# A change to a kernel

A Trainium2 kernel in Tile. Each change is traced through the code before it is run; then its result is given, and at the end why.

## The inputs

From the reference program:

~~~python
D_MODEL = 1024
BATCH = 1
SEQ = 1024
DEPTH = 2
GRID_W = 64
CTX_LEN = 256
HEAD_DIM = 64
ATTN_SCALE = HEAD_DIM ** -0.5
CONV_A_CH = D_MODEL // 2
CONV_A_WIDTH = 31
CONV_B_CH = D_MODEL // 2
CONV_B_WIDTH = 3
CONV_SPLITS = [CONV_A_CH, 2 * CONV_A_CH, 2 * CONV_A_CH + CONV_B_CH, 2 * CONV_A_CH + 2 * CONV_B_CH]
CONV_IN_COLS = 2 * CONV_A_CH + 3 * CONV_B_CH
CONV_OUT_ROWS = CONV_A_CH + CONV_B_CH
GQA_Q_HEADS = (D_MODEL // 2) // HEAD_DIM
GQA_KV_HEADS = GQA_Q_HEADS // 4
NA_HEADS = (D_MODEL // 2) // HEAD_DIM
NA_WIN_ROWS = 8
NA_WIN_COLS = 16
Q_BLOCK = 128
ROPE_THETA = 10000.0
ROPE_AXIS_DIM = HEAD_DIM // 2
Q_COLS_C = GQA_Q_HEADS * HEAD_DIM
KV_COLS_C = GQA_KV_HEADS * HEAD_DIM
COLS_D = NA_HEADS * HEAD_DIM
ATTN_SPLITS = [Q_COLS_C, Q_COLS_C + KV_COLS_C, Q_COLS_C + 2 * KV_COLS_C,
               Q_COLS_C + 2 * KV_COLS_C + COLS_D, Q_COLS_C + 2 * KV_COLS_C + 2 * COLS_D]
ATTN_IN_COLS = Q_COLS_C + 2 * KV_COLS_C + 3 * COLS_D
N_GROUPS = 4
~~~

The reference program's inputs, by name, type and shape:

~~~text
x: float32 [1, 1024, 1024]
c: float32 [1, 1024]
ctx: float32 [1, 256, 1024]
c_ctx: float32 [1024]
ada_w: float32 [2, 1024, 6144]
ada_b: float32 [2, 6144]
ln1_g: float32 [2, 1024]
ln1_b: float32 [2, 1024]
ln2_g: float32 [2, 1024]
ln2_b: float32 [2, 1024]
conv_w_in: float32 [1, 1024, 2560]
conv_w_out: float32 [1, 1024, 1024]
conv_a_dw_w: float32 [1, 31, 512]
conv_a_dw_b: float32 [1, 512]
conv_a_ln_g: float32 [1, 512]
conv_a_ln_b: float32 [1, 512]
conv_b_dw_w: float32 [1, 3, 512]
attn_w_in: float32 [1, 1024, 2304]
attn_w_out: float32 [1, 1024, 1024]
q_norm_g: float32 [1, 64]
k_norm_g: float32 [1, 64]
na_rel_bias: float32 [1, 8, 15, 31]
router_w1: float32 [2, 1024, 4]
router_b1: float32 [2, 4]
router_w2: float32 [2, 1024, 32]
router_b2: float32 [2, 32]
expert_w_gate: float32 [2, 32, 1024, 512]
expert_w_up: float32 [2, 32, 1024, 512]
expert_w_down: float32 [2, 32, 512, 1024]
~~~

## The kernel

This version passes the check below. Parts that the changes do not touch are left out, as marked.

~~~python
from contextlib import ExitStack
import numpy as np
import concourse.bass as bass
import concourse.tile as tile
from concourse import mybir
F32 = mybir.dt.float32
F32R = mybir.dt.float32r
BF = mybir.dt.bfloat16
I32 = mybir.dt.int32
AF = mybir.ActivationFunctionType
OP = mybir.AluOpType
AX = mybir.AxisListType
ET = mybir.EngineType
PS = bass.MemoryType.PSUM
DR = bass.MemoryType.DRAM
D = 1024
NL, NC = 1024, 256
NT = NL + NC
E = 32
ALPHA = 4.0 ** 0.25
LN_EPS = 1e-5
RMS_EPS = 1e-6
SCALE = 64 ** -0.5
NEG = -1e30
class Ctx:
    def __init__(self, nc, tc):
        self.nc, self.tc, self.bufs, self.sfx = nc, tc, {}, ""
    def buf(self, name, shape, dt, n=2, ps=False):
        if self.sfx and name in ("sel", "gf", "gi_i", "xg", "xT"):
            name, n = name + self.sfx, {"xT": 2, "gf": 2}.get(name, 1)
        if name not in self.bufs:
            pool = self.mps if ps else self.mp
            self.bufs[name] = [0, [pool.tile(list(shape), dt, name=f"{name}{i}") for i in range(n)]]
        b = self.bufs[name]
        b[0] += 1
        return b[1][b[0] % len(b[1])]
    def piece(self):
        t = self.ring[self.ring_i % len(self.ring)]
        self.ring_i += 1
        return t
NFIRST = 2
HEAVY, LIGHT = 7, 3
def step_of_rank():
    steps = list(range(NFIRST))
    rest = list(range(NFIRST, E))
    heavy, light = rest[:HEAVY], rest[HEAVY:]
    order = []
    for h in heavy:
        order += light[:LIGHT] + [h]
        light = light[LIGHT:]
    order = steps + order + light
    inv = [0] * E
    for i, r in enumerate(order):
        inv[r] = i
    return inv
def consts(K):
    nc, p = K.nc, K.cp
    K.iota_f = p.tile([128, 128], F32, name="iota_f")
    nc.gpsimd.iota(K.iota_f, pattern=[[1, 128]], base=0, channel_multiplier=0, allow_small_or_imprecise_dtypes=True)
    jp = p.tile([128, 128], F32, name="jp")
    nc.gpsimd.iota(jp, pattern=[[1, 128]], base=0, channel_multiplier=-1, allow_small_or_imprecise_dtypes=True)
    K.ident = p.tile([128, 128], F32, name="ident")
    nc.vector.tensor_scalar(K.ident, jp, 0.0, None, op0=OP.is_equal)
    K.before = p.tile([128, 128], BF, name="before")
    nc.vector.tensor_scalar(K.before, jp, 0.0, None, op0=OP.is_gt)
    K.ones_b = p.tile([128, 128], BF, name="ones_b")
    nc.vector.memset(K.ones_b, 1.0)
    K.onesf = p.tile([128, 64], F32, name="onesf")
    nc.vector.memset(K.onesf, 1.0)
    K.mean5 = p.tile([128, 128], F32, name="mean5")
    nc.vector.memset(K.mean5, 1.0 / 512.0)
    K.eps = p.tile([128, 2], F32, name="eps")
    nc.vector.memset(K.eps[:, 0:1], LN_EPS)
    nc.vector.memset(K.eps[:, 1:2], RMS_EPS)
    K.pcol = p.tile([128, 1], F32, name="pcol")
    nc.gpsimd.iota(K.pcol, pattern=[[1, 1]], base=0, channel_multiplier=1, allow_small_or_imprecise_dtypes=True)
    K.qcol = p.tile([128, 1], F32, name="qcol")
    K.hcol = p.tile([128, 1], F32, name="hcol")
    for q in range(4):
        nc.vector.memset(K.qcol[32 * q:32 * q + 32], float(q))
        nc.vector.memset(K.hcol[32 * q:32 * q + 32], float(q // 2))
    K.rep = {}
    for r in (2, 4):
        v = p.tile([128, r, 128 // r], BF, name=f"rep{r}")
        for q in range(r):
            nc.vector.tensor_scalar(v[:, q], jp[:, 0:128 // r], 0.0, None, op0=OP.is_equal)
        K.rep[r] = v.rearrange("p r n -> p (r n)")
    K.thr = p.tile([128, 9], F32, name="thr")
    nc.gpsimd.iota(K.thr, pattern=[[128, 9]], base=128, channel_multiplier=0, allow_small_or_imprecise_dtypes=True)
    K.R = p.tile([128, 10, E, 4], BF, name="R")
    nc.vector.memset(K.R, 1.0)
    nc.vector.tensor_copy(K.R[:, :, :, 0], K.pcol[:, :, None].to_broadcast([128, 10, E]))
    for t in range(10):
        nc.vector.memset(K.R[:, t, :, 1], float(t))
    K.dcol = p.tile([128, 1], F32, name="dcol")
    K.order = p.tile([128, E], F32, name="order")
    for r, i in enumerate(step_of_rank()):
        nc.vector.memset(K.order[:, r:r + 1], float(i))
    K.bonus = p.tile([128, E], F32, name="bonus")
    nc.vector.tensor_scalar(K.bonus, K.iota_f[:, 0:E], -1.0, float(E - 1), op0=OP.mult, op1=OP.add)
    for e in range(NFIRST):
        nc.vector.memset(K.bonus[:, e:e + 1], 1e6 * (NFIRST - e))
    K.posm = p.tile([128, 10, E], F32, name="posm")
    K.gates = p.tile([128, 10, 2], F32, name="gates")
    K.meta = p.tile([1, 4 * E], I32, name="meta")
    K.fcnt = p.tile([128, E], F32, name="fcnt")
def ada(K, l, third):
    nc, a = K.nc, K.a
    with K.tc.tile_pool(name="ada", bufs=1) as p, K.tc.tile_pool(name="adaps", bufs=1, space=PS) as pp:
        ab = p.tile([128, 512], F32, name="ab")
        for j in range(4):
            c0 = third * 2048 + j * 512
            nc.scalar.dma_start(ab[32 * j:32 * j + 32], a["adab"][l:l + 1, c0:c0 + 512].partition_broadcast(32))
        ps = pp.tile([128, 512], F32, name="adp")
        for i in range(4):
            w = K.piece()
            nc.sync.dma_start(w, a["adaw"][l, third, i])
            wv = w.rearrange("p (k n) -> p k n", k=2)
            for kk in range(2):
                k = 2 * i + kk
                for j in range(4):
                    nc.tensor.matmul(ps[32 * j:32 * j + 32], K.sT[:, k], wv[:, kk, 512 * j:512 * j + 512],
                                     start=(k == 0), stop=(k == 7))
        s = p.tile([128, 512], F32, name="ads")
        nc.vector.tensor_tensor(s, ps, ab, op=OP.add)
        if third == 0:
            pt = pp.tile([128, 4, 128], F32, name="adt")
            for i in range(4):
                nc.tensor.transpose(pt[:, i], s[:, 128 * i:128 * i + 128], K.ident)
            K.cols[l] = K.cp.tile([128, 4, 4, 2], F32, name=f"cols{l}")
            nc.vector.tensor_copy(K.cols[l], pt.rearrange("p i (j r) -> p i j r", j=4)[:, :, :, 0:2])
            nc.vector.tensor_scalar(K.cols[l][:, :, 2:4], K.cols[l][:, :, 2:4], 1.0, None, op0=OP.add)
        else:
            for m in range(2):
                for j in range(4):
                    c0 = third * 2048 + j * 512
                    nc.gpsimd.dma_start(K.adad[l, m:m + 1, c0:c0 + 512], s[32 * j + m:32 * j + m + 1])
def col(K, l, m, what, k):
    j, i = divmod(k, 4)
    return K.cols[l][:, i, 2 * what + j, m:m + 1]
def row_bc(K, pool, l, m, what, name):
    t = pool.tile([128, D], F32, name=name)
    K.nc.gpsimd.dma_start(t, K.adad[l, m:m + 1, what * D:what * D + D].partition_broadcast(128))
    return t
def ln_core(K, p, u, n):
    nc = K.nc
    st = p.tile([128, 2, 6], F32, name="ln_st")
    for i in range(2):
        nc.vector.bn_stats(st[:, i], u[:, 512 * i:512 * i + 512])
    mv = p.tile([128, 2], F32, name="ln_mv")
    nc.vector.bn_aggr(mv, st)
    r = p.tile([128, 2], F32, name="ln_r")
    nc.scalar.activation(r[:, 0:1], mv[:, 1:2], AF.Sqrt, bias=K.eps[:, 0:1])
    nc.vector.reciprocal(r[:, 0:1], r[:, 0:1])
    nc.vector.scalar_tensor_tensor(r[:, 1:2], mv[:, 0:1], -1.0, r[:, 0:1], op0=OP.mult, op1=OP.mult)
    nc.scalar.activation(n, u, AF.Identity, bias=r[:, 1:2], scale=r[:, 0:1])
class Post:
    def __init__(K_self, K, l, p, pp):
        s = K_self
        nc, a = K.nc, K.a
        s.K, s.l, s.p, s.pp = K, l, p, pp
        s.lg = p.tile([128, 10, 36], F32, name="lg", bufs=1)
        s.rw = p.tile([128, 8, 64], F32, name="rw", bufs=1)
        nc.scalar.dma_start(s.rw, a["rw"][l])
        s.rb = p.tile([128, 36], F32, name="rb", bufs=1)
        nc.scalar.dma_start(s.rb, a["rb"][l])
        s.g = p.tile([128, D], F32, name="ln1g", bufs=1)
        nc.scalar.dma_start(s.g, a["lnp"][l, 0:1].partition_broadcast(128))
        s.b = p.tile([128, D], F32, name="ln1b", bufs=1)
        nc.scalar.dma_start(s.b, a["lnp"][l, 1:2].partition_broadcast(128))
        s.m = None
    def cond(s, m):
        if s.m == m:
            return
        K, p, nc = s.K, s.p, s.K.nc
        s.m = m
        s.g1 = row_bc(K, p, s.l, m, 2, "g1")
        s.sh2 = row_bc(K, p, s.l, m, 3, "sh2")
        s.sc2 = row_bc(K, p, s.l, m, 4, "sc2")
        nc.vector.tensor_scalar(s.sc2, s.sc2, 1.0, None, op0=OP.add)
    def tile(s, t, y, x):
        K, p, pp, nc = s.K, s.p, s.pp, s.K.nc
        v = nc.vector
        u = p.tile([128, D], F32, name="u")
        for o in range(2):
            v.tensor_tensor(u[:, 512 * o:512 * o + 512], y[o], s.g1[:, 512 * o:512 * o + 512], op=OP.mult)
        v.scalar_tensor_tensor(u, x, ALPHA, u, op0=OP.mult, op1=OP.add)
        n = p.tile([128, D], F32, name="n")
        ln_core(K, p, u, n)
        v.tensor_tensor(n, n, s.g, op=OP.mult)
        v.tensor_tensor(n, n, s.b, op=OP.add)
        nc.scalar.dma_start(K.x1d[128 * t:128 * t + 128], n)
        h = p.tile([128, D], F32, name="h2")
        v.tensor_tensor(h, n, s.sc2, op=OP.mult)
        v.tensor_tensor(h, h, s.sh2, op=OP.add)
        nc.scalar.dma_start(K.h2d[128 * t:128 * t + 128], h)
        hT = p.tile([128, 8, 128], F32, name="h2T")
        for i in range(2):
            pt = pp.tile([128, 4, 128], F32, name="ptp")
            for k in range(4):
                c = 128 * (4 * i + k)
                nc.tensor.transpose(pt[:, k], h[:, c:c + 128], K.ident)
            nc.scalar.activation(hT[:, 4 * i:4 * i + 4], pt, AF.Copy)
        pl = pp.tile([128, 128], F32, name="pl")
        for k in range(8):
            nc.tensor.matmul(pl[0:64], s.rw[:, k], hT[:, k], start=(k == 0), stop=(k == 7))
        lt = p.tile([64, 128], F32, name="lt")
        v.tensor_copy(lt, pl[0:64])
        pq = pp.tile([128, 64], F32, name="pq")
        nc.tensor.transpose(pq, lt, K.ident[0:64, 0:64])
        v.tensor_tensor(s.lg[:, t], pq[:, 0:36], s.rb, op=OP.add)
PADA, PADB = 15, 1
LATA, CTXA, WA = 0, NL + 2 * PADA, NL + NC + 2 * PADA
LATB, CTXB, WB = 0, NL + 2 * PADB, NL + NC + 2 * PADB
CH = [(0, 512, 0), (512, 512, 0), (1024, 256, 1)]
def conv_layer(K):
    nc, tc, a = K.nc, K.tc, K.a
    v = nc.vector
    with ExitStack() as st:
        yp = st.enter_context(tc.tile_pool(name="yp", bufs=1))
        yT = yp.tile([128, 8, NT], F32, name="yT")
        with ExitStack() as s1:
            hp = s1.enter_context(tc.tile_pool(name="hp", bufs=1))
            wp = s1.enter_context(tc.tile_pool(name="cw", bufs=2))
            pp = s1.enter_context(tc.tile_pool(name="cps", bufs=1, space=PS))
            hT = hp.tile([128, 8, NT], F32, name="hT")
            for k in range(8):
                x = wp.tile([128, 1340], F32, name="pad", bufs=4)[:, :NT]
                nc.scalar.dma_start(x, a["xT"][:, k])
                for m, (c0, n) in enumerate(((0, NL), (NL, NC))):
                    v.tensor_scalar(hT[:, k, c0:c0 + n], x[:, c0:c0 + n], col(K, 0, m, 1, k), col(K, 0, m, 0, k),
                                    op0=OP.mult, op1=OP.add)
            small = {}
            for nm, n in (("dwa", 124), ("dba", 4), ("lga", 4), ("lba", 4), ("dwb", 12)):
                small[nm] = hp.tile([128, n], F32, name=nm)
                nc.scalar.dma_start(small[nm], a[nm])
            acc = hp.tile([128, 4, WA], F32, name="acc")
            def mm(ps, w, c, c0, n):
                for k in range(8):
                    nc.tensor.matmul(ps[:, :n], w[:, k, 128 * c:128 * c + 128], hT[:, k, c0:c0 + n],
                                     start=(k == 0), stop=(k == 7))
            for g in range(4):
# ... lines 243 to 246 left out
                pad = wp.tile([128, 1340], F32, name="pad", bufs=4)
# ... lines 248 to 250 left out
                for c0, n, m in CH:
                    pv = pp.tile([128, 512], F32, name="pv", bufs=2)
                    pg = pp.tile([128, 512], F32, name="pg", bufs=2)
                    mm(pg, w, 1, c0, n)
                    mm(pv, w, 0, c0, n)
                    sg = wp.tile([128, 512], F32, name="sg")
# ... lines 257 to 260 left out
                if g == 3:
# ... lines 262 to 264 left out
                    for d in range(1, 31):
                        tp = wp.tile([128, WA], F32, name="tap", bufs=1)
# ... lines 267 to 274 left out
            for g in range(4):
# ... lines 276 to 278 left out
                pad = wp.tile([128, 1340], F32, name="pad", bufs=4)
# ... lines 280 to 282 left out
                for c0, n, m in CH:
                    pv = pp.tile([128, 512], F32, name="pv", bufs=2)
                    pg = pp.tile([128, 512], F32, name="pg", bufs=2)
                    mm(pg, w, 1, c0, n)
                    mm(pv, w, 2, c0, n)
                    sg = wp.tile([128, 512], F32, name="sg")
# ... lines 289 to 291 left out
                cb = wp.tile([128, 1340], F32, name="pad", bufs=4)[:, :WB]
# ... lines 293 to 296 left out
                for c0, n, m in CH:
                    pv = pp.tile([128, 512], F32, name="pv", bufs=2)
# ... lines 299 to 301 left out
            for c0, n, m in CH:
                o = c0 if m == 0 else CTXA
                pm = pp.tile([128, 512], F32, name="pm")
                for g in range(4):
                    nc.tensor.matmul(pm[:, :n], K.mean5, acc[:, g, o:o + n], start=(g == 0), stop=(g == 3))
                pw = pp.tile([128, 512], F32, name="pw")
                for g in range(4):
                    v.tensor_tensor(acc[:, g, o:o + n], acc[:, g, o:o + n], pm[:, :n], op=OP.subtract)
                    sq = wp.tile([128, 512], F32, name="sg")
                    nc.scalar.activation(sq[:, :n], acc[:, g, o:o + n], AF.Square)
                    nc.tensor.matmul(pw[:, :n], K.mean5, sq[:, :n], start=(g == 0), stop=(g == 3))
                rs = wp.tile([128, 512], F32, name="rs")
# ... lines 314 to 327 left out
        p = st.enter_context(tc.tile_pool(name="post", bufs=2))
        pp = st.enter_context(tc.tile_pool(name="postps", bufs=1, space=PS))
# ... lines 330 to 332 left out
def mix_out(K, ps, yT, wo, T, xrow, pp, p):
    nc = K.nc
    for t in range(T):
        ps.cond(0 if t < 8 else 1)
        x = p.tile([128, D], F32, name="xres")
# ... lines 338 to 340 left out
        for o in range(2):
            y = pp.tile([128, 512], F32, name=f"py{o}", bufs=2)
# ... lines 343 to 346 left out
        ps.tile(t, ys, x)
def route(K, lg, T, p, pp):
# ... lines 349 to 353 left out
    def tl(shape, name, dt=F32):
        return p.tile(shape, dt, name="r_" + name, bufs=1)
# ... lines 356 to 366 left out
    v.tensor_tensor(x1, x1, K.iota_f[:, None, 0:4].to_broadcast([128, T, 4]), op=OP.add)
    gi = tl([128, T], "gi")
    v.tensor_reduce(gi, x1, axis=AX.X, op=OP.min)
    oh = tl([128, T, 4], "oh")
    v.tensor_tensor(oh, x1, gi[:, :, None].to_broadcast([128, T, 4]), op=OP.is_equal)
    pen = tl([128, T, 4], "pen")
    v.tensor_scalar(pen, oh, 1.0, 1e30, op0=OP.subtract, op1=OP.mult)
    lm = tl([128, T, E], "lm")
    g4 = "p t (g j) -> p t g j"
    v.tensor_tensor(lm.rearrange(g4, g=4), l2.rearrange(g4, g=4), oh[:, :, :, None].to_broadcast([128, T, 4, 8]),
                    op=OP.mult)
    v.tensor_tensor(lm.rearrange(g4, g=4), lm.rearrange(g4, g=4), pen[:, :, :, None].to_broadcast([128, T, 4, 8]),
                    op=OP.add)
    M = tl([128, T, E], "M", BF)
    hot, vals = [], []
    for k in range(2):
        mv = tl([128, T], f"mv{k}")
        v.tensor_reduce(mv, lm, axis=AX.X, op=OP.max)
        xi = tl([128, T, E], f"xi{k}")
        v.tensor_tensor(xi, lm, mv[:, :, None].to_broadcast([128, T, E]), op=OP.is_equal)
        v.scalar_tensor_tensor(xi, xi, -64.0, K.iota_f[:, None, 0:E].to_broadcast([128, T, E]), op0=OP.mult, op1=OP.add)
        mi = tl([128, T], f"mi{k}")
        v.tensor_reduce(mi, xi, axis=AX.X, op=OP.min)
        h = tl([128, T, E], f"h{k}")
        v.tensor_tensor(h, xi, mi[:, :, None].to_broadcast([128, T, E]), op=OP.is_equal)
        if k == 0:
            v.scalar_tensor_tensor(lm, h, -3e30, lm, op0=OP.mult, op1=OP.add)
        vals.append(mv)
        hot.append(h)
    v.tensor_tensor(M, hot[0], hot[1], op=OP.add)
    ps0 = pp.tile([128, T, E], F32, name="pl")
    for t in range(T):
        nc.tensor.matmul(ps0[:, 0], K.ones_b, M[:, t], start=(t == 0), stop=(t == T - 1))
    cnt0 = tl([128, E], "cnt0")
    v.tensor_copy(cnt0, ps0[:, 0])
    d = tl([128, T], "d")
    v.tensor_tensor(d, vals[1], vals[0], op=OP.subtract)
    nc.scalar.activation(d, d, AF.Exp)
    key = tl([128, E], "key")
    v.scalar_tensor_tensor(key, cnt0, 32.0, K.bonus, op0=OP.mult, op1=OP.add)
    big = tl([128, E, E], "big")
    v.tensor_tensor(big, key[:, None, :].to_broadcast([128, E, E]), key[:, :, None].to_broadcast([128, E, E]),
                    op=OP.is_gt)
    rank = tl([128, E], "rank")
    v.tensor_reduce(rank, big, axis=AX.X, op=OP.add)
    io = K.iota_f[:, 0:E]
    v.tensor_tensor(big, rank[:, :, None].to_broadcast([128, E, E]), io[:, None, :].to_broadcast([128, E, E]),
                    op=OP.is_equal)
    v.tensor_tensor(big, big, K.order[:, None, :].to_broadcast([128, E, E]), op=OP.mult)
    step = tl([128, E], "step")
    v.tensor_reduce(step, big, axis=AX.X, op=OP.add)
    stepb = step[:, None, :].to_broadcast([128, T, E])
    for k in range(2):
        v.tensor_tensor(hot[k], hot[k], stepb, op=OP.mult)
        mi = tl([128, T], f"mi{k}")
        v.tensor_reduce(mi, hot[k], axis=AX.X, op=OP.add)
        v.tensor_tensor(hot[k], io[:, None, :].to_broadcast([128, T, E]), mi[:, :, None].to_broadcast([128, T, E]),
                        op=OP.is_equal)
    v.tensor_tensor(M, hot[0], hot[1], op=OP.add)
    v.tensor_copy(K.R[:, :T, :, 2], hot[1])
    ps = pp.tile([128, T, E], F32, name="ptp")
    nc.tensor.matmul(ps, K.before, M, start=True, stop=True)
    ps2 = pp.tile([128, T, E], F32, name="pl")
    nc.tensor.matmul(ps2, K.ones_b, M, start=True, stop=True)
    run = tl([128, T + 1, E], "run")
    v.memset(run[:, 0], 0.0)
    for t in range(T):
        v.tensor_tensor(run[:, t + 1], run[:, t], ps2[:, t], op=OP.add)
    cnt = run[:, T]
    v.tensor_tensor(posm, run[:, :T], ps, op=OP.add)
    f9 = tl([128, E, 9], "f9")
    v.tensor_tensor(f9, cnt[:, :, None].to_broadcast([128, E, 9]), K.thr[:, None, :].to_broadcast([128, E, 9]),
                    op=OP.is_gt)
    nf = tl([128, E], "nf")
    v.tensor_reduce(nf, f9, axis=AX.X, op=OP.add)
    v.tensor_scalar(K.fcnt, nf, 128.0, None, op0=OP.mult)
    tail = tl([128, E], "tail")
    v.tensor_tensor(tail, cnt, K.fcnt, op=OP.subtract)
    v.tensor_tensor(posm, posm, K.fcnt[:, None, :].to_broadcast([128, T, E]), op=OP.subtract)
    off = tl([128, T, E], "off")
    v.tensor_scalar(off, M, 1.0, 1e5, op0=OP.subtract, op1=OP.mult)
    v.tensor_tensor(posm, posm, off, op=OP.add)
    mt = tl([128, 4, E], "mt")
    v.tensor_scalar(mt[:, 0], tail, 0.0, None, op0=OP.is_gt)
    v.scalar_tensor_tensor(mt[:, 1], tail, 32.0, mt[:, 0], op0=OP.is_gt, op1=OP.add)
    v.scalar_tensor_tensor(mt[:, 2], tail, 64.0, mt[:, 1], op0=OP.is_gt, op1=OP.add)
    v.tensor_scalar(mt[:, 1], nf, 0.0, 4.0, op0=OP.is_gt, op1=OP.mult)
    v.tensor_tensor(mt[:, 0], mt[:, 1], mt[:, 2], op=OP.max)
    v.tensor_tensor(big, step[:, None, :].to_broadcast([128, E, E]), io[:, :, None].to_broadcast([128, E, E]),
                    op=OP.is_equal)
    v.tensor_tensor(big, big, io[:, None, :].to_broadcast([128, E, E]), op=OP.mult)
    v.tensor_reduce(mt[:, 1], big, axis=AX.X, op=OP.add)
    v.tensor_copy(mt[:, 3], nf)
    v.tensor_copy(K.meta, mt[0:1].rearrange("p a e -> p (a e)"))
    g = tl([128, T], "g")
    v.tensor_scalar(g, d, 1.0, None, op0=OP.add)
    v.reciprocal(g, g)
    v.tensor_tensor(gates[:, :, 0], g, pg, op=OP.mult)
    v.tensor_tensor(g, g, d, op=OP.mult)
    v.tensor_tensor(gates[:, :, 1], g, pg, op=OP.mult)
def sel(K, e, T, b=None, dcol=None):
    v = K.nc.vector
    pos = K.posm[:, :T, e]
    if b is not None or dcol is not None:
        pb = K.buf("pb", [128, 10], F32, 2)
        if dcol is not None:
            v.tensor_scalar(pb[:, :T], pos, dcol, None, op0=OP.add)
        else:
            v.tensor_scalar(pb[:, :T], pos, K.fcnt[:, e:e + 1], -128.0 * b, op0=OP.add, op1=OP.add)
        pos = pb[:, :T]
    s = K.buf("sel", [128, 10, 128], BF, 4)
    v.tensor_tensor(s[:, :T], K.iota_f[:, None, :].to_broadcast([128, T, 128]),
                    pos[:, :, None].to_broadcast([128, T, 128]), op=OP.is_equal)
    return s
def gidx(K, s, e, T):
    ps = K.buf("ps_i", [128, 4], F32, 1, True)
    for t in range(T):
        K.nc.tensor.matmul(ps, s[:, t], K.R[:, t, e, :], start=(t == 0), stop=(t == T - 1))
    return ps
def gather(K, e, T, s):
    nc, v = K.nc, K.nc.vector
    ps = gidx(K, s, e, T)
    g = K.buf("gf", [128, 4], F32, 4)
    v.tensor_copy(g, ps)
    gi = K.buf("gi_i", [128, 1], I32, 3)
    v.scalar_tensor_tensor(gi, g[:, 1:2], 128.0, g[:, 0:1], op0=OP.mult, op1=OP.add)
    xg = K.buf("xg", [128, D], F32, 2)
    nc.gpsimd.indirect_dma_start(out=xg, out_offset=None, in_=K.h2d,
                                 in_offset=bass.IndirectOffsetOnAxis(ap=gi[:, :1], axis=0))
    return xg, g
def scat_idx(K, g, T, rep, qc):
    v = K.nc.vector
    a = K.buf("sa", [128, 3], F32, 2)
    si = K.buf("si", [128, 1], I32, 2)
    v.scalar_tensor_tensor(a[:, 0:1], g[:, 1:2], 128.0, g[:, 0:1], op0=OP.mult, op1=OP.add)
    v.scalar_tensor_tensor(a[:, 1:2], g[:, 2:3], float(128 * T), a[:, 0:1], op0=OP.mult, op1=OP.add)
    v.scalar_tensor_tensor(a[:, 2:3], g[:, 3:4], -8192.0, a[:, 1:2], op0=OP.mult, op1=OP.add)
    if rep == 1:
        v.tensor_scalar(si, a[:, 2:3], 8192.0, None, op0=OP.add)
    else:
        v.tensor_scalar(a[:, 0:1], a[:, 2:3], 8192.0, float(rep), op0=OP.add, op1=OP.mult)
        v.tensor_scalar(si, a[:, 0:1], qc, None, op0=OP.add)
    return si
def transp(K, xg):
    nc = K.nc
    pt = K.buf("pt", [128, 8, 128], F32, 1, True)
    for k in range(8):
        nc.tensor.transpose(pt[:, k], xg[:, 128 * k:128 * k + 128], K.ident)
    xT = K.buf("xT", [128, 8, 128], F32, 2)
    nc.scalar.activation(xT[:, 0:4], pt[:, 0:4], AF.Copy)
    nc.vector.tensor_copy(xT[:, 4:8], pt[:, 4:8])
    return xT
def scatter(K, y, si, T, rep):
    n = 2 * 128 * T
    dst = K.ysk[0:n] if rep == 1 else K.ysk[0:n].rearrange("n (r d) -> (n r) d", r=rep)
    K.nc.gpsimd.indirect_dma_start(out=dst, out_offset=bass.IndirectOffsetOnAxis(ap=si[:, :1], axis=0), in_=y,
                                   in_offset=None, bounds_check=n * rep - 1, oob_is_err=False)
def arm(K, cls, xT, w, g, T, fill=None, late=None):
    nc, v = K.nc, K.nc.vector
    if cls:
        nc.scalar.preload_act_table(AF.Silu)
    rep = {0: 0, 1: 4, 2: 2, 3: 1}[cls]
    if cls == 3:
        G = K.buf("psG", [128, 512], F32, 1, True)
        U = K.buf("psU", [128, 512], F32, 1, True)
        for o, out in enumerate((G, U)):
            for k in range(8):
                nc.tensor.matmul(out, xT[:, k], w[k // 4][:, k % 4, 512 * o:512 * o + 512], start=(k == 0), stop=(k == 7))
        W = 512
    elif cls:
        n, W = 128 // rep, 512 // rep
        GU = K.buf("psG", [128, 512], F32, 1, True)[:, :2 * W].rearrange("p (g c) -> p g c", g=2)
        for k in range(8):
            wk = w[k // 4][:, k % 4].rearrange("p (g c) -> p g c", g=2)
            for j in range(rep):
                nc.tensor.matmul(GU[n * j:n * j + n], xT[:, k, 0:n], wk[:, :, W * j:W * j + W], start=(k == 0),
                                 stop=(k == 7))
        G, U = GU[:, 0], GU[:, 1]
    if cls:
        sg = K.buf("sg", [128, 512], F32, 1)
        h = K.buf("h", [128, 512], F32, 1)
        nc.scalar.activation(sg[:, :W], G, AF.Silu)
        v.tensor_tensor(h[:, :W], sg[:, :W], U, op=OP.mult)
    if rep > 1:
        gb = K.buf("gb", [128, 4], BF, 2)
        v.tensor_copy(gb, g)
        pr = K.buf("ps_i", [128, 4], F32, 1, True)
        nc.tensor.matmul(pr, K.rep[rep], gb, start=True, stop=True)
        g = K.buf("gs", [128, 4], F32, 2)
        v.tensor_copy(g, pr)
    if fill:
        fill()
    if cls:
        ph = K.buf("ph", [128, 4, 128], F32, 1, True)
        nch = W // 128
        for c in range(nch):
            nc.tensor.transpose(ph[:, c], h[:, 128 * c:128 * c + 128], K.ident)
        hT = K.buf("hT", [128, 4, 128], F32, 1)
        nc.scalar.activation(hT[:, :nch], ph[:, :nch], AF.Copy)
        si = scat_idx(K, g, T, rep, {1: None, 2: K.hcol, 4: K.qcol}[rep])
    if late:
        late()
    if not cls:
        return
    y = K.buf("y", [128, D], F32, 2)
    if rep == 1:
        for o in range(2):
            Y = K.buf(f"psY{o}", [128, 512], F32, 1, True)
            for c in range(4):
                nc.tensor.matmul(Y, hT[:, c], w[2][:, c, 512 * o:512 * o + 512], start=(c == 0), stop=(c == 3))
            if o:
                nc.scalar.activation(y[:, 512:], Y, AF.Copy)
            else:
                v.tensor_copy(y[:, :512], Y)
        scatter(K, y, si, T, 1)
    else:
        Wd = D // rep
        Y = K.buf("psY0", [128, 512], F32, 1, True)
        for j in range(rep):
            for c in range(nch):
                for q in range(rep):
                    nc.tensor.matmul(Y[n * q:n * q + n, :Wd], hT[:, c, n * j:n * j + n],
                                     w[2][:, j * nch + c, Wd * q:Wd * q + Wd], start=(j == 0 and c == 0),
                                     stop=(j == rep - 1 and c == nch - 1))
        v.tensor_copy(y[:, :Wd], Y[:, :Wd])
        scatter(K, y[:, :Wd], si, T, rep)
def vload(nc, ap, engs, lo, hi):
    return nc.values_load_multi_w_load_instructions(ap, engines=engs, min_val=lo, max_val=hi, bass_reorder=False)[1][0]
NRX = 5
NSTAT = 3
def experts(K, l, T):
    nc, tc = K.nc, K.tc
    A, B, W, SEL = {}, {}, {}, {}
    n_ring = len(K.ring)
    def meta(what, i, engs, lo, hi):
        c = what * E + i
        return vload(nc, K.meta[0:1, c:c + 1], engs, lo, hi)
    def stage_w(p0, p1):
        p = p0
        while p < min(p1, 3 * E):
            i = p // 3
            qs = range(p % 3, min(3, p1 - 3 * i))
            p += len(qs)
            for q in qs:
                W.setdefault(i, []).append(K.piece())
            if i < NFIRST:
                for q in qs:
                    nc.sync.dma_start(W[i][q], K.a["we"][l, i, q])
            else:
                arm_i = meta(0, i, [ET.SP], 0, 4)
                with tc.If(arm_i > 0):
                    e = meta(1, i, [ET.SP], 0, E - 1)
                    src = K.a["we"][l, bass.ds(e, 1)].rearrange("a q p n -> (a q) p n")
                    for q in qs:
                        nc.sync.dma_start(W[i][q], src[q])
    def wk(i):
        return [w.rearrange("p (k n) -> p k n", k=4) for w in W[i]]
    def stage_s(i):
        if i < E:
            SEL[i] = sel(K, i, T)
    def stage_a(i):
        if i < E:
            A[i] = gather(K, i, T, SEL[i])
    def stage_b(i):
        if i < E:
            B[i] = transp(K, A[i][0])
    def branches(it):
        keep = {k: b[0] for k, b in K.bufs.items()}
        for c in it:
            for k in K.bufs:
                K.bufs[k][0] = keep.get(k, 0)
            yield c
    def f_gather(i, b):
        K.sfx = "_f"
        r = gather(K, i, T, sel(K, i, T, b))
        K.sfx = ""
        return r
    def f_transp(xg):
        K.sfx = "_f"
        r = transp(K, xg)
        K.sfx = ""
        return r
    def whole(i, b, xT, g, nf):
        keep = {k: v[0] for k, v in K.bufs.items()}
        with tc.If(nf > b + 1) as cmp:
            if b + 1 < NSTAT:
                xg2, g2 = f_gather(i, b + 1)
                nxt = []
                arm(K, 3, xT, wk(i), g, T, fill=lambda: nxt.append(f_transp(xg2)))
                whole(i, b + 1, nxt[0], g2, nf)
            else:
                arm(K, 3, xT, wk(i), g, T)
                nc.vector.tensor_scalar(K.dcol, K.fcnt[:, i:i + 1], -128.0 * NSTAT, None, op0=OP.add)
                with tc.For_i(NSTAT, nf, 1):
                    K.sfx = "_f"
                    xg2, g2 = gather(K, i, T, sel(K, i, T, None, K.dcol))
                    nc.vector.tensor_scalar(K.dcol, K.dcol, -128.0, None, op0=OP.add)
                    xT2 = transp(K, xg2)
                    K.sfx = ""
                    arm(K, 3, xT2, wk(i), g2, T)
        for k in K.bufs:
            K.bufs[k][0] = keep.get(k, 0)
        with cmp.Else():
            arm(K, 3, xT, wk(i), g, T)
    stage_w(0, n_ring)
    for i in range(3):
        stage_s(i)
    stage_a(0)
    stage_a(1)
    stage_b(0)
    for i in range(E):
        which = meta(0, i, mybir.ALL_ENGINES, 0, 4)
        def fill():
            stage_a(i + 2)
            stage_b(i + 1)
        def late():
            stage_s(i + 3)
        xT, g = B[i], A[i][1]
        for c in branches(tc.Switch(which, 5)):
            if c < 4:
                arm(K, c, xT, wk(i), g, T, fill, late)
            else:
                nf = meta(3, i, mybir.ALL_ENGINES, 0, 9)
                tcl = meta(2, i, mybir.ALL_ENGINES, 0, 3)
                xg2, g2 = f_gather(i, 0)
                nxt = []
                def fill2():
                    fill()
                    nxt.append(f_transp(xg2))
                for cc in branches(tc.Switch(tcl, 4)):
                    if cc:
                        arm(K, cc, xT, wk(i), g, T, fill2, late)
                whole(i, 0, nxt[0], g2, nf)
        stage_w(3 * i + n_ring, 3 * i + 3 + n_ring)
def moe(K, l, T):
    tc = K.tc
    K.bufs = {}
    with tc.tile_pool(name="mp", bufs=1) as K.mp, tc.tile_pool(name="mps", bufs=1, space=PS) as K.mps:
        base = K.ring
        K.ring = base[K.ring_i % len(base):] + base[:K.ring_i % len(base)] + \
            [K.mp.tile([128, 4096], F32, name=f"ringx{i}") for i in range(NRX)]
        K.ring_i = 0
        with tc.manual_schedule():
            experts(K, l, T)
        K.ring, K.ring_i = base, 0
def norm2(K, l, T, out):
    nc, tc, a = K.nc, K.tc, K.a
    v = nc.vector
    with tc.tile_pool(name="n2", bufs=2) as p:
        g = p.tile([128, D], F32, name="ln2g", bufs=1)
        nc.scalar.dma_start(g, a["lnp"][l, 2:3].partition_broadcast(128))
        b = p.tile([128, D], F32, name="ln2b", bufs=1)
        nc.scalar.dma_start(b, a["lnp"][l, 3:4].partition_broadcast(128))
        g2 = [row_bc(K, p, l, m, 5, f"g2_{m}") for m in range(2 if T > 8 else 1)]
        for t in range(T):
            y = p.tile([128, 2, D], F32, name="yy")
            nc.sync.dma_start(y, K.ysk[0:256 * T].rearrange("(k t p) d -> t p k d", k=2, p=128)[t])
            x = p.tile([128, D], F32, name="x1")
            nc.scalar.dma_start(x, K.x1d[128 * t:128 * t + 128])
            s = p.tile([128, D], F32, name="s")
            v.tensor_scalar(s, y[:, 0], K.gates[:, t, 0:1], None, op0=OP.mult)
            v.scalar_tensor_tensor(s, y[:, 1], K.gates[:, t, 1:2], s, op0=OP.mult, op1=OP.add)
            v.tensor_tensor(s, s, g2[0 if t < 8 else 1], op=OP.mult)
            v.scalar_tensor_tensor(s, x, ALPHA, s, op0=OP.mult, op1=OP.add)
            n = p.tile([128, D], F32, name="n")
            ln_core(K, p, s, n)
            v.tensor_tensor(n, n, g, op=OP.mult)
            v.tensor_tensor(n, n, b, op=OP.add)
            nc.scalar.dma_start(out[128 * t:128 * t + 128], n)
def split(K, p, z, n, dup, name):
    nc = K.nc
    r = 2 if dup else 1
    s = p.tile([128, n, 2 * r, 64], F32R, name=name)
    nc.scalar.activation(s[:, :, 0:r], z[:, :, None, :].to_broadcast([128, n, r, 64]), AF.Copy)
    nc.vector.tensor_tensor(s[:, :, r:2 * r], z[:, :, None, :].to_broadcast([128, n, r, 64]),
                            s[:, :, 0:r].bitcast(F32), op=OP.subtract)
    return s
def rms_rope(K, p, z, n, gain, rope):
    nc, v = K.nc, K.nc.vector
    z3 = z.rearrange("p (n d) -> p n d", d=64)
    sq = p.tile([128, 8, 64], F32, name="rr_sq", bufs=1)[:, :n]
    nc.scalar.activation(sq, z3, AF.Square)
    ss = p.tile([128, 8], F32, name="rr_ss")[:, :n]
    v.tensor_reduce(ss, sq, axis=AX.X, op=OP.add)
    nc.scalar.activation(ss, ss, AF.Sqrt, scale=1.0 / 64.0, bias=K.eps[:, 1:2])
    v.reciprocal(ss, ss)
    q = p.tile([128, 8, 64], F32, name="rr_q", bufs=1)[:, :n]
    v.tensor_tensor(q, z3, ss[:, :, None].to_broadcast([128, n, 64]), op=OP.mult)
    v.tensor_tensor(q, q, gain[:, None, :].to_broadcast([128, n, 64]), op=OP.mult)
    if rope is None:
        return q
    c, s = rope
    o = p.tile([128, 8, 64], F32, name="rr_o", bufs=1)[:, :n]
    w = p.tile([128, 8, 64], F32, name="rr_w", bufs=1)[:, :n]
    q5 = q.rearrange("p n (a h d) -> p n a h d", a=2, h=2)
    w5 = w.rearrange("p n (a h d) -> p n a h d", a=2, h=2)
    s4 = s.rearrange("p (a h d) -> p a h d", a=2, h=2)
    for h in range(2):
        for ax in range(2):
            v.tensor_tensor(w5[:, :, ax, h], q5[:, :, ax, 1 - h],
                            s4[:, ax, h][:, None, :].to_broadcast([128, n, 16]), op=OP.mult)
    v.tensor_tensor(o, q, c[:, None, :].to_broadcast([128, n, 64]), op=OP.mult)
    v.tensor_tensor(o, o, w, op=OP.add)
    return o
def attn_layer(K):
    nc, tc, a = K.nc, K.tc, K.a
    v = nc.vector
    with ExitStack() as st:
        with ExitStack() as s1:
            gp = s1.enter_context(tc.tile_pool(name="gq", bufs=1))
            Qs = gp.tile([128, 8, NL], F32R, name="Qs")
            Ks = gp.tile([128, 2, 2, NT], F32R, name="Ks")
            Vc = gp.tile([128, 10, 128], F32, name="Vc")
            with ExitStack() as s2:
                hp = s2.enter_context(tc.tile_pool(name="ah", bufs=1))
                p = s2.enter_context(tc.tile_pool(name="aw", bufs=2))
                pp = s2.enter_context(tc.tile_pool(name="aps", bufs=2, space=PS))
                hT = hp.tile([128, 8, NT], F32, name="ahT")
                rope = hp.tile([128, 8, 2, 64], F32, name="rope")
                nc.scalar.dma_start(rope, a["rope"])
                qkg = hp.tile([128, 2, 64], F32, name="qkg")
                nc.scalar.dma_start(qkg, a["qkg"])
                for t in range(10):
                    m = 0 if t < 8 else 1
                    x = p.tile([128, D], F32, name="x2")
                    nc.scalar.dma_start(x, K.x2d[128 * t:128 * t + 128])
                    for i in range(2):
                        pt = pp.tile([128, 4, 128], F32, name="apt")
                        for k in range(4):
                            c = 128 * (4 * i + k)
                            nc.tensor.transpose(pt[:, k], x[:, c:c + 128], K.ident)
                        for k in range(4):
                            kk = 4 * i + k
                            v.tensor_scalar(hT[:, kk, 128 * t:128 * t + 128], pt[:, k], col(K, 1, m, 1, kk),
                                            col(K, 1, m, 0, kk), op0=OP.mult, op1=OP.add)
                def proj(w, n, t):
                    ps = pp.tile([128, 512], F32, name="apz")
                    for k in range(8):
                        nc.tensor.matmul(ps[:, :n], hT[:, k, 128 * t:128 * t + 128], w[:, k], start=(k == 0),
                                         stop=(k == 7))
                    return ps[:, :n]
                def weights(i, n):
                    w = K.piece()
                    nc.sync.dma_start(w[:, :8 * n], a["wat"][i][:, :8 * n])
                    return w[:, :8 * n].rearrange("p (k n) -> p k n", k=8)
                def to_cols(s, dst, nb):
                    for i0 in range(0, nb, 4):
                        pt = pp.tile([128, 4, 128], F32, name="apt")
                        c = min(4, nb - i0)
                        for i in range(c):
                            nc.tensor.transpose(pt[:, i], s[:, i0 + i].bitcast(F32), K.ident)
                        dst(i0, c, pt[:, :c])
# ... lines 819 to 834 left out
                for i in range(3):
                    w = weights(2 + i, 512)
                    for t in range(8 if i == 0 else 10):
                        z = proj(w, 512, t)
                        zs = p.tile([128, 512], F32, name="zs")
# ... lines 840 to 848 left out
        p = st.enter_context(tc.tile_pool(name="post1", bufs=2))
        pp = st.enter_context(tc.tile_pool(name="postps1", bufs=1, space=PS))
        ps = Post(K, 1, p, pp)
        def oload(t):
            o = p.tile([128, 8, 128], F32, name="ol")
            nc.sync.dma_start(o, K.od[:, :, 128 * t:128 * t + 128].rearrange("c p n -> p c n"))
            return o
        mix_out(K, ps, oload, wo, 8, lambda t: K.x2d[128 * t:128 * t + 128], pp, p)
        route(K, ps.lg, 8, p, pp)
def attend(K, p, pp, Sm, nk, s_scale, PT, j, sums):
    nc, v = K.nc, K.nc.vector
    mx = p.tile([128, 2], F32, name="mx", bufs=4)
    v.tensor_reduce(mx[:, 0:1], Sm, axis=AX.X, op=OP.max)
    v.tensor_scalar(mx[:, 1:2], mx[:, 0:1], -s_scale, None, op0=OP.mult)
    P = p.tile([128, nk], F32, name="P")
    nc.scalar.activation(P, Sm, AF.Exp, bias=mx[:, 1:2], scale=s_scale, accum_out=sums)
    for i0 in range(0, nk // 128, 4):
        c = min(4, nk // 128 - i0)
        pt = pp.tile([128, 4, 128], F32, name="ppt", bufs=1)
# ... lines 868 to 874 left out
def out_pair(K, p, pp, PT, nch, vof, sums, dst):
    nc, v = K.nc, K.nc.vector
    O = pp.tile([128, 2, 128], F32, name="pO", bufs=1)
# ... lines 878 to 880 left out
    rc = p.tile([128, 2], F32, name="rc")
    v.reciprocal(rc, sums)
    dg = p.tile([128, 2, 128], F32, name="dg")
# ... lines 884 to 886 left out
    rb = p.tile([128, 128], F32, name="rb")
    nc.scalar.activation(rb, O[:, 1], AF.Copy)
    o = p.tile([128, 128], F32, name="o_pair")
    v.tensor_tensor(o, O[:, 0], rb, op=OP.mult)
    nc.sync.dma_start(dst, o)
def gqa(K, Qs, Ks, Vc):
    nc, tc = K.nc, K.tc
    with tc.tile_pool(name="ga", bufs=2) as p, tc.tile_pool(name="gps", bufs=2, space=PS) as pp:
        for t in range(8):
            for c in range(4):
                kv = c // 2
                PT = p.tile([128, 2, 10, 128], F32, name="PT")
                sums = p.tile([128, 2], F32, name="sums")
                for j in range(2):
                    h = 2 * c + j
                    S = pp.tile([128, NT], F32, name="S")
# ... lines 903 to 908 left out
def na_rows(t):
    if t < 2:
        return 0, 4
    if t > 5:
        return 4, 4
    return t - 2, 5
def na(K):
    nc, tc, a = K.nc, K.tc, K.a
    v = nc.vector
    with tc.tile_pool(name="nv", bufs=1) as vp, tc.tile_pool(name="na", bufs=2) as p, tc.tile_pool(name="nps", bufs=2, space=PS) as pp:
        Vd = vp.tile([128, 10, 512], F32, name="Vd")
        nc.scalar.dma_start(Vd, K.zd[2].rearrange("(t p) n -> p t n", p=128))
        for c in range(4):
            Q = p.tile([128, 2, NL], F32R, name="nQ", bufs=1)
            Kk = p.tile([128, 2, 2, NT], F32R, name="nK", bufs=1)
            bias = p.tile([128, 2, 1536], F32, name="nb", bufs=1)
            nc.scalar.dma_start(bias, a["nab"][:, 2 * c:2 * c + 2])
            for i in range(2):
                for t in range(8 if i == 0 else 10):
                    z = p.tile([128, 128], F32, name="nz", bufs=3)
# ... lines 929 to 932 left out
                    pt = pp.tile([128, 4, 128], F32, name="ppt", bufs=1)
# ... lines 934 to 937 left out
            for t in range(8):
# ... lines 939 to 944 left out
                PT = p.tile([128, 2, 7, 128], F32, name="nPT")
                sums = p.tile([128, 2], F32, name="sums")
                for j in range(2):
                    S = pp.tile([128, 3, 512], F32, name="nS")
# ... lines 949 to 953 left out
                    SS = p.tile([128, 896], F32, name="SS")
# ... lines 955 to 962 left out
def body(nc, tc, a, out, dbg=None):
    K = Ctx(nc, tc)
    K.a = a
    with ExitStack() as st:
        K.cp = st.enter_context(tc.tile_pool(name="cp", bufs=1))
        rp = st.enter_context(tc.tile_pool(name="ringp", bufs=1))
        dp = st.enter_context(tc.tile_pool(name="dram", bufs=1, space=DR))
        K.ring, K.ring_i = [rp.tile([128, 4096], F32, name=f"ring{i}") for i in range(3)], 0
        def dram(name, shape):
            return dbg[name] if dbg and name in dbg else dp.tile(shape, F32, name=name)
        K.x1d = dram("x1d", [NT, D])
        K.h2d = dram("h2d", [NT, D])
        K.ysk = dram("ysk", [2 * NT, D])
        K.x2d = dram("x2d", [NT, D])
        K.zd = dram("zd", [3, NT, 512])
        K.od = dram("od", [8, 128, NL])
        K.adad = dram("adad", [2, 2, 6 * D])
        consts(K)
        K.cols = {}
        cc = K.cp.tile([128, 8, 2], F32, name="cc")
        nc.scalar.dma_start(cc, a["cc"])
        K.sT = K.cp.tile([128, 8, 32], F32, name="sT")
# ... lines 985 to 996 left out
def layout(i):
# ... lines 998 to 1000 left out
    r["xr"] = f(xr)
    r["xT"] = f(xr.T.reshape(8, 128, NT).transpose(1, 0, 2))
    r["cc"] = f(np.stack([i["c"][0], i["c_ctx"]], -1).reshape(8, 128, 2).transpose(1, 0, 2))
    r["adaw"] = f(i["ada_w"].reshape(2, 4, 2, 128, 3, 2048).transpose(0, 4, 1, 3, 2, 5)).reshape(2, 3, 4, 128, 4096)
# ... lines 1005 to 1057 left out
def kernel(**inputs):
# ... lines 1059 to 1063 left out
    for name, v in arrays.items():
        feed[f"in_{name}_dram"] = v
        a[name] = nc.dram_tensor(f"in_{name}_dram", v.shape, mybir.dt.from_np(v.dtype), kind="ExternalInput").ap()
    out = nc.dram_tensor("out_0_dram", (NL, D), F32, kind="ExternalOutput").ap()
# ... lines 1068 to 1072 left out
~~~

## The check

Each version is built for the chip and then run in the instruction-level simulator with its race detector on. The run must end, and the outputs must be finite and agree with the reference within bounds. A version can fail by a data race, a semaphore race, a deadlock, NaN or inf, wrong values, a read of memory that it has not written, or a refusal by the build. The simulator fills memory that was never written with NaN and refuses most reads of bytes that still belong to an earlier tile. Tile gives a tile its slot at its first write; tiles of one tag take their slots in the order in which the code first writes them, while other ready work may be reordered; a deadlock over slots is found when the kernel is built. The race detector takes semaphore waits and drains, with what follows from them, as order. Queue order serves between TensorE's matmuls and transposes, except in the row-tile case below; on another engine it does not order a compute instruction's write after an earlier compute instruction's read, whatever the distance. It also counts as data races, when nothing orders them, two engines on one PSUM bank and 32-partition quadrant, reads included; two matmuls from different row tiles of one tiling mode into one bank and quadrant; and two Pool instructions in which different Q7 cores both read or both write the same 16 partitions, the cores being counted from each operand's start partition. A wait on an engine's compute instruction covers its earlier compute instructions. Most reads of SBUF or PSUM bytes last written under another tensor's name are refused, padding included.

## Change 1, to the kernel above

~~~diff
--- before.py
+++ after.py
@@ -27,7 +27,7 @@
         self.nc, self.tc, self.bufs, self.sfx = nc, tc, {}, ""
     def buf(self, name, shape, dt, n=2, ps=False):
         if self.sfx and name in ("sel", "gf", "gi_i", "xg", "xT"):
-            name, n = name + self.sfx, {"xT": 2, "gf": 2}.get(name, 1)
+            name, n = name + self.sfx, {"xT": 2, "gf": 3, "xg": 2, "sel": 1, "gi_i": 2}[name]
         if name not in self.bufs:
             pool = self.mps if ps else self.mp
             self.bufs[name] = [0, [pool.tile(list(shape), dt, name=f"{name}{i}") for i in range(n)]]
@@ -474,7 +474,7 @@
         else:
             v.tensor_scalar(pb[:, :T], pos, K.fcnt[:, e:e + 1], -128.0 * b, op0=OP.add, op1=OP.add)
         pos = pb[:, :T]
-    s = K.buf("sel", [128, 10, 128], BF, 4)
+    s = K.buf("sel", [128, 10, 128], BF, 5)
     v.tensor_tensor(s[:, :T], K.iota_f[:, None, :].to_broadcast([128, T, 128]),
                     pos[:, :, None].to_broadcast([128, T, 128]), op=OP.is_equal)
     return s
@@ -486,18 +486,18 @@
 def gather(K, e, T, s):
     nc, v = K.nc, K.nc.vector
     ps = gidx(K, s, e, T)
-    g = K.buf("gf", [128, 4], F32, 4)
+    g = K.buf("gf", [128, 4], F32, 5)
     v.tensor_copy(g, ps)
-    gi = K.buf("gi_i", [128, 1], I32, 3)
+    gi = K.buf("gi_i", [128, 1], I32, 4)
     v.scalar_tensor_tensor(gi, g[:, 1:2], 128.0, g[:, 0:1], op0=OP.mult, op1=OP.add)
-    xg = K.buf("xg", [128, D], F32, 2)
+    xg = K.buf("xg", [128, D], F32, 3)
     nc.gpsimd.indirect_dma_start(out=xg, out_offset=None, in_=K.h2d,
                                  in_offset=bass.IndirectOffsetOnAxis(ap=gi[:, :1], axis=0))
     return xg, g
 def scat_idx(K, g, T, rep, qc):
     v = K.nc.vector
-    a = K.buf("sa", [128, 3], F32, 2)
-    si = K.buf("si", [128, 1], I32, 2)
+    a = K.buf("sa", [128, 3], F32, 4)
+    si = K.buf("si", [128, 1], I32, 4)
     v.scalar_tensor_tensor(a[:, 0:1], g[:, 1:2], 128.0, g[:, 0:1], op0=OP.mult, op1=OP.add)
     v.scalar_tensor_tensor(a[:, 1:2], g[:, 2:3], float(128 * T), a[:, 0:1], op0=OP.mult, op1=OP.add)
     v.scalar_tensor_tensor(a[:, 2:3], g[:, 3:4], -8192.0, a[:, 1:2], op0=OP.mult, op1=OP.add)
@@ -568,7 +568,7 @@
         late()
     if not cls:
         return
-    y = K.buf("y", [128, D], F32, 2)
+    y = K.buf("y", [128, D], F32, 3)
     if rep == 1:
         for o in range(2):
             Y = K.buf(f"psY{o}", [128, 512], F32, 1, True)
@@ -624,9 +624,13 @@
     def stage_s(i):
         if i < E:
             SEL[i] = sel(K, i, T)
+    heavy = set(range(NFIRST)) | set(step_of_rank()[NFIRST:NFIRST + HEAVY])
+    F0 = {}
     def stage_a(i):
         if i < E:
             A[i] = gather(K, i, T, SEL[i])
+            if i in heavy:
+                F0[i] = f_gather(i, 0)
     def stage_b(i):
         if i < E:
             B[i] = transp(K, A[i][0])
@@ -669,18 +673,18 @@
         with cmp.Else():
             arm(K, 3, xT, wk(i), g, T)
     stage_w(0, n_ring)
+    for i in range(4):
+        stage_s(i)
     for i in range(3):
-        stage_s(i)
-    stage_a(0)
-    stage_a(1)
+        stage_a(i)
     stage_b(0)
     for i in range(E):
         which = meta(0, i, mybir.ALL_ENGINES, 0, 4)
         def fill():
-            stage_a(i + 2)
+            stage_a(i + 3)
             stage_b(i + 1)
         def late():
-            stage_s(i + 3)
+            stage_s(i + 4)
         xT, g = B[i], A[i][1]
         for c in branches(tc.Switch(which, 5)):
             if c < 4:
@@ -688,7 +692,7 @@
             else:
                 nf = meta(3, i, mybir.ALL_ENGINES, 0, 9)
                 tcl = meta(2, i, mybir.ALL_ENGINES, 0, 3)
-                xg2, g2 = f_gather(i, 0)
+                xg2, g2 = F0[i] if i in heavy else f_gather(i, 0)
                 nxt = []
                 def fill2():
                     fill()
~~~

### Trace

1. The diff, hunk by hunk.
- `buf`: suffixed counts become `xT_f` 2, `gf_f` 3, `xg_f` 2 (was 1), `sel_f` 1, `gi_i_f` 2 (was 1).
- `sel`: `sel` 4 to 5 slots.
- `gather`: `gf` 4 to 5, `gi_i` 3 to 4, `xg` 2 to 3.
- `scat_idx`: `sa` and `si` 2 to 4.
- `arm`: `y` 2 to 3.
- `experts`: new `heavy` and `F0`; `stage_a` also runs `f_gather(i, 0)` for heavy steps.
- Prologue: four `stage_s`, three `stage_a`; the loop uses distances 3 and 4.
- Case 4 takes `F0[i]` for heavy steps and otherwise still calls `f_gather(i, 0)`.

2. Space, in bytes per partition, each tile rounded to 32.
- Rings: (3 + 5) x 16384 = 131072.
- Printed `cp` tiles: 2816 for the seven matrices, 128 for eps and columns, 512 for rep, 64 thr, 2560 R, 32 dcol, 256 order and bonus, 1280 posm, 96 gates, 512 meta, 128 fcnt, 256 cols, 64 cc, 1024 sT. Sum 9728.
- `mp` large tiles: sel 12800, sel_f 2560, xg 12288, xg_f 8192, xT 8192, xT_f 8192, sg, h and hT 6144, y 12288. Sum 70656.
- `mp` small tiles: pb 128, gf 160, gf_f 96, gi_i 128, gi_i_f 64, sa 128, si 128, gb 64, gs 64. Sum 960.
- Total 212416. The Trainium skill's SBUF page gives about 208 KiB usable, 212992 bytes. The printed tiles fit with a few hundred bytes left; part of `body` is left out.

3. PSUM: no new name. `ps_i`, psG, psU, ph, psY0 and psY1 take six banks, and `pt` at 4096 bytes takes two. That is eight, as before.

4. Base rotations. Does `xg` with 3 slots hold? In fill of step i, `stage_a(i + 3)` is issued before `stage_b(i + 1)`. Live are i+1, i+2 and i+3; `xg` of step i was already transposed. Three slots suffice. `gf` must keep i through i+3, four of five. `sel`: i+1 to i+3 are live when `late` writes i+4, four of five. These hold, and every case of the Switch advances those names equally.

5. Which steps are heavy? `step_of_rank` orders ranks 0, 1, then three light and one heavy: 0, 1, 9, 10, 11, 2, 12, 13, 14, 3, and so on. Ranks 2 to 8 land on steps 5, 9, 13, 17, 21, 25, 29. So `heavy` = {0, 1, 5, 9, ..., 29}. The prefetch for step 5 is issued in step 2, for step 9 in step 6: always a step that is not heavy itself.

6. Prologue counters of the suffixed names. `b[0] += 1` precedes the modulo. `F0[0]`: counter 1, so `xg_f1`, `gf_f1`. `F0[1]`: counter 2, so `xg_f0`, `gf_f2`. Step 2 is not heavy. These gathers run unconditionally, before the loop.

7. Steps 0 and 1. Fill prefetches steps 3 and 4, neither heavy, so no suffixed gather occurs in cases 0 to 3. In case 4 `F0[i]` is used without another gather. `whole` advances counters and restores them from `keep`. The counter of `xg_f` is 2 on leaving both steps. The normal read of `F0[0]` and `F0[1]` is right when few blocks are full.

8. With many full blocks at step 0: `whole(0, 0)` gathers block 1 into counter 3, `xg_f1`; `whole(0, 1)` under `nf > 2` gathers block 2 into counter 4, `xg_f0`. That slot still holds `F0[1]`, read in step 1. So an expert 0 with more than 384 rows destroys the prefetch of step 1. This depends on the counts.

9. Step 2 by hand, with `branches` resetting to `keep` (counter 2) before each case.
- Cases 0 to 3: `fill()` calls `stage_a(5)`, and `F0[5] = f_gather(5, 0)` takes counter 3: `xg_f1`, `gf_f0`.
- Case 4: step 2 is not heavy, so `f_gather(2, 0)` takes counter 3 first. Then `fill2` calls `fill`, and `F0[5]` takes counter 4: `xg_f0`, `gf_f1`.
Does anything make the two places agree? `F0` is a plain Python dictionary and case 4 is traced last, so the final value is `xg_f0`, `gf_f1`. The nested `branches` keeps counter 3 after the first gather, so it does not restore 2. Nothing closes the mismatch.

10. At run time only one case executes. If step 2 (rank 9) has at most 128 rows, the prefetch for step 5 lies in `xg_f1`, `gf_f0`. If step 5 (rank 2) has more than 128 rows, its case 4 reads `xg_f0`, which holds the rows of step 1, and `gf_f1`, which holds the indices of step 0. Both have been written under those names, so this is no unwritten SBUF read.

11. Consequence. `whole(5, 0, nxt[0], g2, nf)` computes with rows of another expert and scatters through `scat_idx` to rows belonging to step 0's first block. The 128 `ysk` rows of step 5's first full block are written by nobody: the tail arm covers only `posm` after subtraction of `fcnt`, later blocks cover other positions. In layer 0 nothing printed fills `ysk` beforehand.

12. `norm2` then loads `K.ysk[0:256 * T]` entirely. Rows never written are NaN in the simulator. A filled `ysk` would instead give finite wrong values.

13. Middle and last trips. Step 6 prefetches step 9 with the same one-slot difference between cases 0 to 3 and case 4; likewise step 26 for step 29. At steps 29 to 31 the `i < E` tests stop `stage_a`. The mismatch recurs at each heavy step after 1.

14. Does case 4 run with `tcl` 0? `thr` begins at 128 and the compare is strict, so the tail is 1 to 128 and `cc` is nonzero; `nxt[0]` is produced.

15. Races: the new gathers use the same kinds of operands, SBUF on Pool's queue and VectorE reads of `ps_i`. No printed line removes a wait, and the misread names are those that the code traced, so dependencies are drawn on the wrong slot without being missing.

16. Weighing. The slot mismatch is certain in the code and takes effect once a heavy step from 5 on has more than 128 rows while the step three before it has not; the seven spaced heavy steps suggest that the counts do this. The overwrite of step 8 and the tight space are less likely. The forecast is NaN from the unwritten `ysk` rows in layer 0, with finite wrong values as the nearest alternative.

Verdict before the run: it produces NaN or inf (chance of passing: 13 in 100).

### Result

The version produced NaN or inf.

~~~text
NonfiniteError: ysk_68 has 142336 nan elements, 54.296875%
~~~

## Trying a fix

Steps 9 to 12 found it: `F0` names a slot that differs between Switch cases. The message's 142336 elements are 139 unwritten `ysk` rows, 54.296875% of the 256 rows in one `norm2` load. Prefetches get their own `xg_p` and `gf_p`, which also closes step 8's overwrite.

~~~diff
--- before.py
+++ after.py
@@ -28,5 +28,5 @@
     def buf(self, name, shape, dt, n=2, ps=False):
         if self.sfx and name in ("sel", "gf", "gi_i", "xg", "xT"):
-            name, n = name + self.sfx, {"xT": 2, "gf": 3, "xg": 2, "sel": 1, "gi_i": 2}[name]
+            name, n = name + self.sfx, {"xT": 2, "gf": 2}.get(name, 1)
         if name not in self.bufs:
             pool = self.mps if ps else self.mp
@@ -630,6 +630,6 @@
         if i < E:
             A[i] = gather(K, i, T, SEL[i])
-            if i in heavy:
-                F0[i] = f_gather(i, 0)
+            if i in heavy and i != 1:
+                F0[i] = f_gather(i, 0, "_p")
     def stage_b(i):
         if i < E:
@@ -641,7 +641,9 @@
                 K.bufs[k][0] = keep.get(k, 0)
             yield c
-    def f_gather(i, b):
+    def f_gather(i, b, sfx="_f"):
         K.sfx = "_f"
-        r = gather(K, i, T, sel(K, i, T, b))
+        s = sel(K, i, T, b)
+        K.sfx = sfx
+        r = gather(K, i, T, s)
         K.sfx = ""
         return r
@@ -702,4 +704,6 @@
                         arm(K, cc, xT, wk(i), g, T, fill2, late)
                 whole(i, 0, nxt[0], g2, nf)
+        if i == 0:
+            F0[1] = f_gather(1, 0, "_p")
         stage_w(3 * i + n_ring, 3 * i + 3 + n_ring)
 def moe(K, l, T):
~~~

Every case now advances the `_p` counters alike, and `whole` touches only `_f`. One `xg_p` slot serves because step 1's prefetch follows step 0's Switch and later prefetches lie four steps apart. `xg_f` returns to one slot, so space grows by 32 bytes, within the counted margin. The remaining risks are uncounted tiles and a fault in the longer base rotations that the NaN hid; both seem small. Chance of passing: 85 in 100.

The patched version passed the check.

The run confirms that `xg_p` and `gf_p` cure the mismatch; the patched version was not run on a chip. It gives up step 1's prologue prefetch, which now follows step 0's Switch, the second slots of `xg_f` and `gi_i_f`, and the third slot of `gf_f`. No run tested these hunks alone. The later step 1 gather follows from the one `xg_p` slot: in the prologue it would overwrite `F0[0]` before step 0 reads it. The code shows no further handle kept across cases with unequal counters.

## Why change 1 failed

The rule comes from the code: `K.buf` picks a slot while Python traces, and `F0[i]` keeps only the tile traced last. A handle set inside a Switch's cases and kept past that Switch is right only if every case that can run fills the slot that the handle names, and nothing overwrites that slot before its use. Before the change each `_f` gather was used within its own case. On a chip the same wrong tiles would be read and the rows left stale, by the code; not run.

The trace in hindsight. The forecast was right, and step 9 decided it: the case-dependent counter against one dictionary entry.

Step 4 is false where it says "`sel`: i+1 to i+3 are live". `fill` has already used `SEL[i + 3]` before `late` writes i+4, so none of them is live then.

Step 11 is false for its example: rows "written by nobody". `F0[13]` takes counter 12, hence `gf_f0`, where step 2 put step 5's indices at counter 3. With light steps outside case 4 and no expert above 256 rows, a full step 13 writes those rows with wrong data. By the same count, if all seven heavy steps from 5 on have more than 128 rows, only the first blocks of steps 25 and 29 then have no later writer.

Above 256 rows a second slip appears that the trace missed. For step 5, `F0[5]` has counter 4 and `whole` gathers block 1 at counter 7, both `gf_f1`, before block 0 has used its indices. So step 11's scatter to step 0's rows holds only up to 256 rows. The separate `gf_p` of the patched version closes this too.

Step 10 names the right slots, but their contents are as it says only if neither step 0 nor step 1 has more than 384 rows and steps 3 and 4 stay out of case 4, since those gathers can write `xg_f0` or `gf_f1` as well. Step 16 guessed at counts; the result settles only that rows went unwritten. Step 8's overwrite is absent from the patched version, since `_f` gathers cannot touch `_p` tiles.

To carry over. When a change prefetches into rotating buffers inside traced branches, compute the slot in each case separately and compare it with the handle the later step keeps. Then follow stale index tiles forward to see which rows are truly never written.
